# A change to a kernel

A Trainium2 kernel in Tile. Each change is traced through the code before it is run; then its result is given, and at the end why.

## The inputs

From the reference program:

~~~python
D_MODEL = 1024
BATCH = 1
SEQ = 1024
DEPTH = 1
CHUNK = 64
Q_BLOCK = 128
MIX = D_MODEL
W_LRU = MIX // 2
LRU_BLOCKS = 8
LRU_BW = W_LRU // LRU_BLOCKS
LRU_C = 8.0
CONV_A = 4
SB_HEADS = 4
SB_DH = MIX // 4 // SB_HEADS
SB_W = SB_HEADS * SB_DH
DF_HEADS = 4
DF_DV = MIX // 4 // DF_HEADS
DF_DQK = DF_DV // 2
DF_W = DF_HEADS * DF_DV
D_FF = ((8 * D_MODEL // 3 + 255) // 256) * 256
CONV_FF = 3
EPS = 1e-6
IN_SIZES = [W_LRU, W_LRU, SB_W, SB_W, SB_W, DF_W, DF_W, DF_W]
P_IN = sum(IN_SIZES)
kernel_name = 'hybrid_rglru_stickbreak_diffattn_convffn'
_drawn_inputs = setup_inputs
def setup_inputs(seed: int = 0) -> dict:
    key = jax.random.key(seed)
    ks = jax.random.split(key, 24)
    f32 = jnp.float32
    def nrm(k, shape, fan_in):
        return jax.random.normal(k, shape, f32) * (fan_in ** -0.5)
    def gain(k, shape):
        return 1.0 + 0.02 * jax.random.normal(k, shape, f32)
    def small(k, shape):
        return 0.01 * jax.random.normal(k, shape, f32)
    a_c = jax.random.uniform(ks[8], (DEPTH, W_LRU), f32, minval=0.9, maxval=0.999)
    a_base = a_c ** (1.0 / LRU_C)
    return {
        'x': jax.random.normal(ks[0], (BATCH, SEQ, D_MODEL), f32),
        'norm1_g': gain(ks[1], (DEPTH, D_MODEL)),
        'w_in': nrm(ks[2], (DEPTH, D_MODEL, P_IN), D_MODEL),
        'conv_a_w': nrm(ks[3], (DEPTH, CONV_A, W_LRU), CONV_A),
        'conv_a_b': small(ks[4], (DEPTH, W_LRU)),
        'w_rgate': nrm(ks[5], (DEPTH, LRU_BLOCKS, LRU_BW, LRU_BW), LRU_BW),
        'b_rgate': small(ks[6], (DEPTH, W_LRU)),
        'w_igate': nrm(ks[7], (DEPTH, LRU_BLOCKS, LRU_BW, LRU_BW), LRU_BW),
        'b_igate': small(ks[9], (DEPTH, W_LRU)),
        'lru_lambda': jnp.log(a_base) - jnp.log1p(-a_base),
        'lam_q1': 0.1 * jax.random.normal(ks[10], (DEPTH, DF_DQK), f32),
        'lam_k1': 0.1 * jax.random.normal(ks[11], (DEPTH, DF_DQK), f32),
        'lam_q2': 0.1 * jax.random.normal(ks[12], (DEPTH, DF_DQK), f32),
        'lam_k2': 0.1 * jax.random.normal(ks[13], (DEPTH, DF_DQK), f32),
        'subln_g': gain(ks[14], (DEPTH, DF_DV)),
        'w_out': nrm(ks[15], (DEPTH, MIX, D_MODEL), MIX),
        'norm2_g': gain(ks[16], (DEPTH, D_MODEL)),
        'w_ff_up': nrm(ks[17], (DEPTH, D_MODEL, 2 * D_FF), D_MODEL),
        'conv_ff_w': nrm(ks[18], (DEPTH, CONV_FF, 2 * D_FF), CONV_FF),
        'conv_ff_b': small(ks[19], (DEPTH, 2 * D_FF)),
        'w_ff_down': nrm(ks[20], (DEPTH, D_FF, D_MODEL), D_FF),
        'final_g': gain(ks[21], (D_MODEL,)),
    }
def setup_inputs(seed=0):
    import zlib
    import numpy as np
    out = dict(_drawn_inputs(seed))
    spreads = {}
    factors = {'norm1_g': 2.986,
     'b_rgate': 31.432,
     'b_igate': 30.299,
     'lam_q2': 200.0,
     'subln_g': 26.122,
     'norm2_g': 4.36,
     'conv_ff_b': 23.028,
     'final_g': 20.753,
     'conv_a_b': 3.01}
    for name, (base, spread) in spreads.items():
        noise = np.random.default_rng([zlib.crc32(name.encode()), seed]).standard_normal(out[name].shape)
        drawn = base * np.exp(spread * noise) if base else spread * noise
        out[name] = __import__('jax').numpy.asarray(drawn.astype(out[name].dtype))
    for name, factor in factors.items():
        out[name] = (out[name] * factor).astype(out[name].dtype)
    return out
~~~

## The kernel

This version passes the check below.

~~~python
from contextlib import ExitStack
import concourse.bass as bass
import concourse.tile as tile
from concourse import bass_utils, mybir
from concourse.masks import make_identity
from concourse._compat import with_exitstack
F32 = mybir.dt.float32
F32R = mybir.dt.float32r
I32 = mybir.dt.int32
AF = mybir.ActivationFunctionType
ALU = mybir.AluOpType
PSUM = bass.MemoryType.PSUM
DRAM = bass.MemoryType.DRAM
P = 128
S = 1024
D = 1024
KT = D // P
HALF = 512
EPS = 1e-6
D_FF = 2816
NF = D_FF // P
LRU_C = 8.0
DF_SCALE = 32.0 ** -0.5
SB_SCALE = 64.0 ** -0.5
SLOPES = [2.0 ** (-2.0 * (h + 1)) for h in range(4)]
NEG = -1.0e30
LAM_INIT = 0.8 - 0.6 * 1.0
FILL_0 = 8.0
FILL_D = 2.6
FILL_S = 2.6
@with_exitstack
def hybrid_trunk(ctx: ExitStack, tc: tile.TileContext, x, norm1_g, w_in, conv_a_w, conv_a_b,
                 w_rgate, b_rgate, w_igate, b_igate, lru_lambda, lam_q1, lam_k1, lam_q2, lam_k2,
                 subln_g, w_out, norm2_g, w_ff_up, conv_ff_w, conv_ff_b, w_ff_down, final_g, out):
    nc = tc.nc
    V, A, G, T = nc.vector, nc.scalar, nc.gpsimd, nc.tensor
    const = ctx.enter_context(tc.tile_pool(name="const", bufs=1))
    small = ctx.enter_context(tc.tile_pool(name="small", bufs=4))
    big = ctx.enter_context(tc.tile_pool(name="big", bufs=6))
    wst = ctx.enter_context(tc.tile_pool(name="wst", bufs=2))
    dram = ctx.enter_context(tc.tile_pool(name="dram", bufs=1, space=DRAM))
    ps2 = ctx.enter_context(tc.tile_pool(name="ps2", bufs=2, space=PSUM))
    bc = ExitStack()
    ps1 = bc.enter_context(tc.tile_pool(name="ps1", bufs=1, space=PSUM))
    def b16(name, shape=(P, 8, HALF)):
        return big.tile(list(shape), F32R, tag="b16", name=name)
    def two_banks(name):
        return ps2.tile([P, S], F32, tag="two", name=name)
    def bank_t(name):
        return ps1.tile([P, HALF], F32, tag="tp", name=name, bufs=2)
    jobs = []
    job_no = {}
    dma_done = [0]
    split_done = [0]
    parts = {}
    raws = {}
    def add_cols(name, w2d, c0):
        job_no[name] = len(jobs)
        jobs.append((name, w2d[:, c0:c0 + P].rearrange("(k p) c -> p k c", p=P), True, None))
    def add_row(name, w2d, k, dst=None):
        job_no[name] = len(jobs)
        jobs.append((name, w2d[k * P:(k + 1) * P, :], False, dst))
    def load_to(n):
        while dma_done[0] < min(n, len(jobs)):
            name, src, cols, _ = jobs[dma_done[0]]
            shape = [P, 8, P] if cols else [P, D]
            raw = wst.tile(shape, F32, tag="wraw", name=f"raw_{name}")
            nc.sync.dma_start(raw, src)
            raws[dma_done[0]] = raw
            dma_done[0] += 1
    def split_to(n):
        load_to(n)
        while split_done[0] < min(n, len(jobs)):
            i = split_done[0]
            name, src, cols, dst = jobs[i]
            shape = [P, 8, P] if cols else [P, D]
            if dst is None:
                hi = wst.tile(shape, F32R, tag="whi", name=f"hi_{name}")
                lo = wst.tile(shape, F32R, tag="wlo", name=f"lo_{name}")
            else:
                hi, lo = dst()
            raw = raws.pop(i)
            A.copy(hi, raw)
            V.tensor_tensor(lo, raw, hi, ALU.subtract)
            parts[name] = (hi, lo)
            split_done[0] += 1
    def weights(name):
        n = job_no[name]
        split_to(n + 1)
        load_to(n + 2)
        return parts.pop(name)
    def ahead(name, more=1):
        n = job_no[name]
        split_to(n + 1 + more)
        load_to(n + 3)
    FT = {}
    for p in range(2):
        FT[f"dk{p}"], FT[f"dq{p}"], FT[f"dv{p}"] = 2048 + P * p, 1792 + P * p, 2304 + P * p
        FT[f"sk{p}"], FT[f"sq{p}"], FT[f"sv{p}"] = 1280 + P * p, 1024 + P * p, 1536 + P * p
    for c in range(4):
        FT[f"xa{c}"], FT[f"ya{c}"] = P * c, 512 + P * c
    first = ["xa0", "ya0", "dk0", "dq0", "dv0"]
    later = ["dk1", "dq1", "dv1", "xa1", "sk0", "sq0", "sv0", "ya1", "sk1", "sq1", "sv1", "xa2",
             "ya2", "xa3", "ya3"]
    for nm in first + later:
        add_cols(nm, w_in[0], FT[nm])
    STREAM = [6, 0, 1, 7]
    KEEP = [4, 2, 3, 5]
    kept = {}
    keep_dst = {}
    for grp in range(4):
        for kt in STREAM:
            add_row(f"wo{grp}_{kt}", w_out[0], kt)
        if grp == 0:
            for kt in KEEP:
                add_row(f"wo{grp}_{kt}", w_out[0], kt, lambda kt=kt: keep_dst["f"](kt))
    NG = NF // 2
    dws = {}
    def down_dst(f):
        g, q = f // 2, f % 2
        if q == 0:
            dws[g] = b16(f"dw_{g}", (P, 2, 2, D))
        return dws[g][:, q, 0, :], dws[g][:, q, 1, :]
    for g in range(NG + 1):
        if g < NG:
            for f in (2 * g, 2 * g + 1):
                add_cols(f"u{f}", w_ff_up[0], f * P)
                add_cols(f"u{NF + f}", w_ff_up[0], (NF + f) * P)
        if g > 0:
            for f in (2 * g - 2, 2 * g - 1):
                add_row(f"wd{f}", w_ff_down[0], f, lambda f=f: down_dst(f))
    ident = const.tile([P, P], F32, name="ident")
    make_identity(nc, ident)
    zero = const.tile([P, P], F32, name="zero")
    bones = const.tile([P, P], F32, name="bones")
    pcol = const.tile([P, 32], F32, name="pcol")
    fcol = const.tile([P, 4 * 44], F32, name="fcol")
    gsub = const.tile([P, 1], F32, name="gsub")
    nlam = const.tile([P, 1], F32, name="nlam")
    spc = const.tile([P, 8], F32, name="spc")
    dfs = const.tile([P, 2], F32, name="dfs")
    caw = lambda k, c: pcol[:, 4 * k + c:4 * k + c + 1]
    cab = lambda c: pcol[:, 16 + c:17 + c]
    brg = lambda c: pcol[:, 20 + c:21 + c]
    big_b = lambda c: pcol[:, 24 + c:25 + c]
    ffw = lambda k, f: fcol[:, 44 * k + f:44 * k + f + 1]
    ffb = lambda f: fcol[:, 132 + f:133 + f]
    def rsqrt_col(ss, scale):
        v = small.tile([P, 1], F32, tag="rv", name="rv")
        y = small.tile([P, 1], F32, tag="ry", name="ry")
        q = small.tile([P, 1], F32, tag="rq", name="rq")
        V.tensor_scalar(v, ss, scale, EPS, ALU.mult, ALU.add)
        A.activation(y, v, AF.Sqrt)
        V.reciprocal(y, y)
        V.scalar_tensor_tensor(q, y, y, v, ALU.mult, ALU.mult)
        V.tensor_scalar(q, q, -0.5, 1.5, ALU.mult, ALU.add)
        V.tensor_tensor(y, y, q, ALU.mult)
        return y
    def transpose_split(hn, hh, hl, t):
        q = (t % 4) * P
        for j in range(2):
            ps = bank_t(f"tp_{t}_{j}").rearrange("p (a b) -> p a b", a=4)
            for k in range(4):
                T.transpose(out=ps[:, k, :], in_=hn[:, (4 * j + k) * P:(4 * j + k + 1) * P], identity=ident)
            h = hh[:, 4 * j:4 * j + 4, q:q + P]
            A.copy(h, ps)
            V.tensor_tensor(hl[:, 4 * j:4 * j + 4, q:q + P], ps, h, ALU.subtract)
    def normed(xt, gb, hn, t):
        ss = small.tile([P, 1], F32, tag="ss", name="ss")
        A.activation(hn, xt, AF.Square, accum_out=ss)
        r = rsqrt_col(ss, 1.0 / D)
        V.scalar_tensor_tensor(hn, xt, r, gb, ALU.mult, ALU.mult)
    qk_dram = {}
    mix_dram = {}
    att_stack = ExitStack()
    att = att_stack.enter_context(tc.tile_pool(name="att", bufs=1))
    def at4(name):
        return att.tile([P, S + 8], F32, tag="at", name=name, bufs=5)
    def lr(name):
        return att.tile([P, S + 8], F32, tag="lr", name=name, bufs=5)
    def c2(name, dt=F32R):
        return att.tile([P, HALF], dt, tag="c2", name=name, bufs=8)
    gb1 = att.tile([P, S], F32, tag="o", name="gb1")
    xts = []
    for t in range(8):
        xt = (lr if t < 5 else at4)(f"x1_{t}")[:, 0:D]
        nc.sync.dma_start(xt, x[0, t * P:(t + 1) * P, :])
        if t == 0:
            nc.sync.dma_start(gb1, norm1_g.broadcast_to([P, D]))
        if t == 2:
            load_to(2)
        xts.append(xt)
    hTh = [b16("hTh0"), b16("hTh1")]
    hTl = [b16("hTl0"), b16("hTl1")]
    def mm3(ps, hi, lo, k, h, cs):
        T.matmul(ps, lhsT=hi[:, k, :], rhs=hTh[h][:, k, cs], start=(k == 0), stop=False)
        T.matmul(ps, lhsT=hi[:, k, :], rhs=hTl[h][:, k, cs], start=False, stop=False)
        T.matmul(ps, lhsT=lo[:, k, :], rhs=hTh[h][:, k, cs], start=False, stop=(k == KT - 1))
    def setup():
        G.memset(zero, 0.0)
        G.memset(bones, 0.0)
        G.memset(bones[0:64, 0:64], 1.0)
        G.memset(bones[64:128, 64:128], 1.0)
        for h in range(4):
            G.memset(dfs[64 * (h % 2):64 * (h % 2) + 64, h // 2:h // 2 + 1], DF_SCALE / SLOPES[h])
        prow = c2("prow", F32)[0:32, 0:P]
        r0 = 0
        for t, n in ((conv_a_w, 16), (conv_a_b, 4), (b_rgate, 4), (b_igate, 4), (lru_lambda, 4)):
            flat = t.rearrange("a b c -> (a b c)") if len(t.shape) == 3 else t.rearrange("a b -> (a b)")
            nc.sync.dma_start(prow[r0:r0 + n, :], flat.rearrange("(r p) -> r p", p=P))
            r0 += n
        pt = bank_t("pt")
        T.transpose(out=pt[:, 0:32], in_=prow, identity=ident[0:32, 0:32])
        V.tensor_copy(pcol, pt[:, 0:32])
        for hh in range(2):
            nc.sync.dma_start(gsub[64 * hh:64 * hh + 64, :], subln_g.rearrange("a d -> d a"))
        V.tensor_scalar(gsub, gsub, 1.0 - LAM_INIT, None, ALU.mult)
        wk = c2("wk", F32)
        lq = wk[:, 0:128].rearrange("p (a b) -> p a b", a=4)
        for j, t in enumerate((lam_q1, lam_k1, lam_q2, lam_k2)):
            nc.sync.dma_start(lq[:, j, :], t.broadcast_to([P, 32]))
        lprod = wk[:, 128:192].rearrange("p (a b) -> p a b", a=2)
        ls = wk[:, 192:194]
        V.tensor_tensor(lprod, lq[:, 0::2, :], lq[:, 1::2, :], ALU.mult)
        V.tensor_reduce(ls, lprod, mybir.AxisListType.X, ALU.add)
        A.activation(ls, ls, AF.Exp)
        V.tensor_tensor(nlam, ls[:, 1:2], ls[:, 0:1], ALU.subtract)
        V.tensor_scalar(nlam, nlam, -LAM_INIT, None, ALU.add)
        lam = pcol[:, 28:32]
        nl, ab, z, z2, po = (wk[:, 200 + 8 * j:204 + 8 * j] for j in range(5))
        V.tensor_scalar(nl, lam, -1.0, None, ALU.mult)
        V.tensor_tensor(ab, lam, nl, ALU.min)
        A.activation(ab, ab, AF.Exp)
        V.tensor_scalar(z, ab, 2.0, None, ALU.add)
        V.reciprocal(z, z)
        V.tensor_tensor(z, z, ab, ALU.mult)
        V.tensor_tensor(z2, z, z, ALU.mult)
        V.memset(po, 1.0 / 15.0)
        for n in (13, 11, 9, 7, 5, 3, 1):
            V.tensor_tensor(po, po, z2, ALU.mult)
            V.tensor_scalar(po, po, 1.0 / n, None, ALU.add)
        V.tensor_tensor(po, po, z, ALU.mult)
        V.tensor_scalar(po, po, 2.0, None, ALU.mult)
        V.tensor_scalar(nl, nl, 0.0, None, ALU.max)
        V.tensor_tensor(po, po, nl, ALU.add)
        V.tensor_scalar(spc[:, 0:4], po, -LRU_C, None, ALU.mult)
        V.tensor_scalar(spc[:, 4:8], po, LRU_C, None, ALU.mult)
    def setup_ff():
        cfw = conv_ff_w.rearrange("a b (r p) -> (a b r) p", p=P)
        cfb = conv_ff_b.rearrange("a (r p) -> (a r) p", p=P)
        for j in range(2):
            frow = c2(f"frow{j}", F32)[0:88, 0:P]
            if j == 0:
                nc.sync.dma_start(frow, cfw[0:88])
            else:
                nc.sync.dma_start(frow[0:44], cfw[88:132])
                nc.sync.dma_start(frow[44:88], cfb)
            pf = bank_t(f"pf{j}")
            T.transpose(out=pf[:, 0:88], in_=frow, identity=ident[0:88, 0:88])
            V.tensor_copy(fcol[:, 88 * j:88 * j + 88], pf[:, 0:88])
    tab = att.tile([P, S], F32, name="tab")
    def setup_tab():
        tabi = at4("tabi")[:, 0:S].bitcast(I32)
        G.iota(tabi, pattern=[[-1, S]], base=896, channel_multiplier=1)
        V.tensor_copy(tab, tabi)
        V.scalar_tensor_tensor(tab, tab, -1.0, tab, ALU.mult, ALU.min)
        G.memset(tab[0:64, S - 64:S], NEG)
    def spill(key, n, scale):
        feats = P // n
        dt = dram.tile([n, 2, feats, S], F32, name=f"d_{key}")
        qk_dram[key] = dt
        def consume(h, ps):
            cs = slice(h * HALF, (h + 1) * HALF)
            hi = c2(f"sh_{key}_{h}")
            lo = c2(f"sl_{key}_{h}")
            src = ps
            if scale is not None:
                src = c2(f"sf_{key}_{h}", F32)
                A.activation(src, ps, AF.Identity, scale=scale)
            A.copy(hi, src)
            V.tensor_tensor(lo, src, hi, ALU.subtract)
            nc.sync.dma_start(dt[:, 0, :, cs], hi.bitcast(F32))
            nc.sync.dma_start(dt[:, 1, :, cs], lo.bitcast(F32))
        return consume
    vts = {}
    def values(key):
        def consume(h, ps):
            if h == 0:
                vts[key] = att.tile([P, 8, 2, 2, 64], F32R, tag="vt", name=f"v_{key}", bufs=2)
            vt = vts[key]
            sf = c2(f"vf_{key}_{h}", F32)
            A.copy(sf, ps)
            tp = bank_t(f"vp_{key}_{h}")
            tpv = tp.rearrange("p (a b c) -> p a b c", a=4, b=2)
            for tb in range(4):
                T.transpose(out=tp[:, tb * P:(tb + 1) * P], in_=sf[:, tb * P:(tb + 1) * P], identity=ident)
            hi = vt[:, 4 * h:4 * h + 4, :, 0, :]
            A.copy(hi, tpv)
            V.tensor_tensor(vt[:, 4 * h:4 * h + 4, :, 1, :], tpv, hi, ALU.subtract)
        return consume
    lru = {}
    def branch_x(c):
        def consume(h, ps):
            if h == 0:
                lru[c] = {"xa": lr(f"xa_{c}")}
                G.memset(lru[c]["xa"][:, 0:3], 0.0)
            A.copy(lru[c]["xa"][:, 3 + h * HALF:3 + (h + 1) * HALF], ps)
            if h == 1:
                recur_gates(c)
        return consume
    def branch_y(c):
        def consume(h, ps):
            if h == 0:
                lru[c]["ya"] = lr(f"ya_{c}")
            A.copy(lru[c]["ya"][:, h * HALF:(h + 1) * HALF], ps)
            if h == 1:
                recur_scan(c)
        return consume
    def recur_gates(c):
        st = lru[c]
        xa = st["xa"]
        xc = lr(f"xc_{c}")[:, 0:S]
        A.activation(xc, xa[:, 3:3 + S], AF.Identity, bias=cab(c), scale=caw(3, c))
        for k in (2, 1, 0):
            V.scalar_tensor_tensor(xc, xa[:, k:k + S], caw(k, c), xc, ALU.mult, ALU.add)
        wg = []
        for nm, w in (("r", w_rgate), ("i", w_igate)):
            raw = c2(f"g{nm}_{c}", F32)
            G.memset(raw[:, 0:P], 0.0)
            for b in range(2):
                nc.sync.dma_start(raw[64 * b:64 * b + 64, 64 * b:64 * b + 64], w[0, 2 * c + b])
            gh = att.tile([P, P], F32R, tag="gw", name=f"gh{nm}_{c}", bufs=4)
            gl = att.tile([P, P], F32R, tag="gw", name=f"gl{nm}_{c}", bufs=4)
            V.tensor_copy(gh, raw[:, 0:P])
            V.tensor_tensor(gl, raw[:, 0:P], gh, ALU.subtract)
            wg.append((gh, gl))
        st["r"] = lr(f"r_{c}")[:, 0:S]
        st["i"] = lr(f"i_{c}")[:, 0:S]
        for h in range(2):
            cs = slice(h * HALF, (h + 1) * HALF)
            xh = c2(f"xh_{c}_{h}")
            xl = c2(f"xl_{c}_{h}")
            A.copy(xh, xc[:, cs])
            V.tensor_tensor(xl, xc[:, cs], xh, ALU.subtract)
            for nm, (gh, gl), b in (("r", wg[0], brg(c)), ("i", wg[1], big_b(c))):
                gp = bank_t(f"gp{nm}_{c}_{h}")
                T.matmul(gp, lhsT=gh, rhs=xh, start=True, stop=False)
                T.matmul(gp, lhsT=gh, rhs=xl, start=False, stop=False)
                T.matmul(gp, lhsT=gl, rhs=xh, start=False, stop=True)
                A.activation(st[nm][:, cs], gp, AF.Sigmoid, bias=b)
        V.tensor_tensor(st["i"], st["i"], xc, ALU.mult)
    def recur_scan(c):
        st = lru[c]
        r, i, ya = st["r"], st["i"], st["ya"][:, 0:S]
        a = lr(f"a_{c}")[:, 0:S]
        th = lr(f"th_{c}")[:, 0:S]
        A.activation(a, r, AF.Exp, scale=spc[:, c:c + 1])
        A.activation(th, r, AF.Tanh, scale=spc[:, 4 + c:5 + c])
        V.tensor_tensor(r, a, a, ALU.mult)
        V.scalar_tensor_tensor(th, r, 1.0, th, ALU.add, ALU.mult)
        A.activation(th, th, AF.Sqrt)
        A.activation(ya, ya, AF.Gelu_apprx_tanh)
        V.tensor_tensor(i, i, th, ALU.mult)
        V.tensor_tensor_scan(th, a, i, 0.0, ALU.mult, ALU.add)
        V.tensor_tensor(th, th, ya, ALU.mult)
        store_mixed(c, th, f"a{c}")
        lru.pop(c)
    def store_mixed(kt, o, name):
        md = dram.tile([2, P, S], F32, name=f"m_{kt}")
        mix_dram[kt] = md
        for h in range(2):
            cs = slice(h * HALF, (h + 1) * HALF)
            hi = c2(f"mh_{name}_{h}")
            lo = c2(f"ml_{name}_{h}")
            A.copy(hi, o[:, cs])
            V.tensor_tensor(lo, o[:, cs], hi, ALU.subtract)
            nc.sync.dma_start(md[0, :, cs], hi.bitcast(F32))
            nc.sync.dma_start(md[1, :, cs], lo.bitcast(F32))
    consumers = {}
    for p in range(2):
        consumers[f"dk{p}"] = spill(f"dk{p}", 4, None)
        consumers[f"dq{p}"] = spill(f"dq{p}", 4, dfs[:, p:p + 1])
        consumers[f"dv{p}"] = values(f"dv{p}")
        consumers[f"sk{p}"] = spill(f"sk{p}", 2, None)
        consumers[f"sq{p}"] = spill(f"sq{p}", 2, None)
        consumers[f"sv{p}"] = values(f"sv{p}")
    for c in range(4):
        consumers[f"xa{c}"] = branch_x(c)
        consumers[f"ya{c}"] = branch_y(c)
    def project(name, early=False):
        hi, lo = weights(name)
        for h in range(2):
            if early:
                ps = two_banks(f"pj_{name}_{h}")[:, 0:HALF]
            else:
                ps = ps1.tile([P, HALF], F32, tag="pj", name=f"pj_{name}_{h}")
            for k in range(KT):
                mm3(ps, hi, lo, k, h, slice(0, HALF))
                if h == 0 and k == 5:
                    ahead(name)
                if k == KT - 1:
                    consumers[name](h, ps)
                yield
    done = set(first)
    def all_projections():
        for nm in later:
            yield from project(nm)
            done.add(nm)
    filler = all_projections()
    debt = [0.0]
    PIECE = 0.65
    def fill(us):
        debt[0] += us
        while debt[0] > 0:
            debt[0] -= PIECE
            if next(filler, "end") == "end":
                debt[0] = 0.0
                return
    def need(*names):
        while not all(n in done for n in names):
            next(filler)
    q0 = {}
    hn1 = {}
    def norm1(t):
        hn1[t] = at4(f"hn1_{t}")[:, 0:D]
        normed(xts[t], gb1, hn1[t], t)
    norm1(0)
    for tp in range(4):
        for t in (2 * tp, 2 * tp + 1):
            if t < 7:
                norm1(t + 1)
            transpose_split(hn1[t], hTh[t // 4], hTl[t // 4], t)
        if tp == 0:
            w0 = weights(first[0])
            ahead(first[0])
            w1 = weights(first[1])
            q0 = {first[0]: (w0, two_banks("pq0")), first[1]: (w1, two_banks("pq1"))}
        for nm in first[:2]:
            (hi, lo), ps = q0[nm]
            for k in range(KT):
                mm3(ps[:, tp * 256:(tp + 1) * 256], hi, lo, k, tp // 2,
                    slice((tp % 2) * 256, (tp % 2) * 256 + 256))
    setup()
    setup_tab()
    ahead(first[1])
    consumers[first[0]](0, q0[first[0]][1][:, 0:HALF])
    consumers[first[0]](1, q0[first[0]][1][:, HALF:S])
    consumers[first[1]](0, q0[first[1]][1][:, 0:HALF])
    consumers[first[1]](1, q0[first[1]][1][:, HALF:S])
    for nm in first[2:]:
        for _ in project(nm, early=True):
            pass
    setup_ff()
    def scores(ps, W, mms):
        Wr = (W + 255) // 256 * 256
        for c0 in range(0, Wr, 512):
            n = min(512, Wr - c0)
            for m, (l, r) in enumerate(mms):
                T.matmul(ps[:, c0:c0 + n], lhsT=l, rhs=r[:, c0:c0 + n], start=(m == 0), stop=(m == len(mms) - 1))
    stacks = {}
    def load_stack(kind, h):
        p, hh = h // 2, h % 2
        st = b16(f"st_{kind}{h}", (P, 4, S))
        stacks[kind, h] = st
        dqt, dkt = qk_dram[f"{kind}q{p}"], qk_dram[f"{kind}k{p}"]
        if kind == "d":
            for sub in range(2):
                e = 2 * hh + sub
                nc.sync.dma_start(st[:, 2 * sub, :].bitcast(F32),
                                  dqt[e:e + 1].rearrange("a h p t -> a (h p) t").broadcast_to([2, 64, S]))
                for hl in range(2):
                    nc.sync.dma_start(st[64 * hl:64 * hl + 64, 2 * sub + 1, :].bitcast(F32),
                                      dkt[e:e + 1, hl].broadcast_to([2, 32, S]))
        else:
            nc.sync.dma_start(st[:, 0, :].bitcast(F32), dqt[hh:hh + 1].rearrange("a h p t -> (a h p) t"))
            for hl in range(2):
                nc.sync.dma_start(st[:, 1 + hl, :].bitcast(F32), dkt[hh:hh + 1, hl].broadcast_to([2, 64, S]))
    def part_a(kind, h, i):
        W = P * (i + 1)
        st = stacks[kind, h]
        if kind == "d":
            mx = small.tile([P, 2], F32, tag="mx", name=f"mx_{h}_{i}")
            sm = small.tile([P, 2], F32, tag="sm", name=f"sm_{h}_{i}")
            es = []
            for sub in range(2):
                ps = two_banks(f"sd_{h}_{i}_{sub}")
                scores(ps, W, [(st[:, 2 * sub, i * P:(i + 1) * P], st[:, 2 * sub + 1, :])])
                e = at4(f"e_{h}_{i}_{sub}")
                V.tensor_tensor_reduce(e[:, 0:W], ps[:, 0:W], tab[:, S - W:S], SLOPES[h], 3.0 * NEG,
                                       ALU.add, ALU.max, mx[:, sub:sub + 1])
                V.tensor_scalar(mx[:, sub:sub + 1], mx[:, sub:sub + 1], -1.0, None, ALU.mult)
                A.activation(e[:, 0:W], e[:, 0:W], AF.Exp, bias=mx[:, sub:sub + 1], accum_out=sm[:, sub:sub + 1])
                es.append(e)
            return es, sm
        ps = two_banks(f"ss_{h}_{i}")
        q = st[:, 0, i * P:(i + 1) * P]
        scores(ps, W, [(q, st[:, 1, :]), (q, st[:, 2, :])])
        gam = at4(f"gam_{h}_{i}")
        bet = at4(f"bet_{h}_{i}")
        A.activation(gam[:, 0:W], ps[:, 0:W], AF.Sigmoid, scale=-SB_SCALE)
        A.activation(bet[:, 0:W], ps[:, 0:W], AF.Sigmoid, scale=SB_SCALE)
        for t, fv in ((gam, 1.0), (bet, 0.0)):
            G.affine_select(out=t[:, W - P:W], in_=t[:, W - P:W], pattern=[[-1, P]],
                            compare_op=ALU.is_ge, fill=fv, base=-1, channel_multiplier=1)
        G.memset(gam[:, W:W + 1], 1.0)
        return gam, bet
    def part_b(kind, h, i, held):
        W = P * (i + 1)
        if kind == "d":
            es, sm = held
            V.reciprocal(sm, sm)
            V.tensor_tensor(sm[:, 1:2], sm[:, 1:2], nlam, ALU.mult)
            V.tensor_scalar(es[1][:, 0:W], es[1][:, 0:W], sm[:, 1:2], None, ALU.mult)
            V.scalar_tensor_tensor(es[0][:, 0:W], es[0][:, 0:W], sm[:, 0:1], es[1][:, 0:W], ALU.mult, ALU.add)
            return es[0]
        gam, bet = held
        V.tensor_tensor_scan(gam[:, 0:W][:, ::-1], gam[:, 0:W][:, ::-1], gam[:, 0:W][:, ::-1],
                             1.0, ALU.mult, ALU.bypass)
        V.tensor_tensor(bet[:, 0:W], bet[:, 0:W], gam[:, 1:W + 1], ALU.mult)
        return bet
    def weighted(ptiles, vt, hh, j, o, name):
        av = ps1.tile([P, 256], F32, tag="av", name=f"av_{name}")
        held = None
        def gather(c, hi, lo):
            for kb in range(2):
                vv = vt[:, 2 * c + kb, hh, :, :].rearrange("p a b -> p (a b)")
                T.matmul(av, lhsT=vv, rhs=hi[:, kb, :], start=(c == 0 and kb == 0), stop=False)
                T.matmul(av, lhsT=vv, rhs=lo[:, kb, :], start=False, stop=(c == j and kb == 1))
        for c in range(j + 1):
            tp = bank_t(f"pt_{name}_{c}").rearrange("p (a b c) -> p a b c", a=2, b=2)
            for kb in range(2):
                for qi in range(2):
                    src = zero if (c == j and kb == 1 and qi == 0) else \
                        ptiles[qi][:, (2 * c + kb) * P:(2 * c + kb + 1) * P]
                    T.transpose(out=tp[:, kb, qi, :], in_=src, identity=ident)
            hi = c2(f"ph_{name}_{c}").rearrange("p (a b) -> p a b", a=2)
            lo = c2(f"pl_{name}_{c}").rearrange("p (a b) -> p a b", a=2)
            tpv = tp.rearrange("p a b c -> p a (b c)")
            A.copy(hi, tpv)
            V.tensor_tensor(lo, tpv, hi, ALU.subtract)
            if held is not None:
                gather(*held)
            held = (c, hi, lo)
            yield
        yield
        gather(*held)
        mine = slice(64 * hh, 64 * hh + 64)
        other = slice(64 - 64 * hh, 128 - 64 * hh)
        sh = c2(f"sh_{name}", F32)
        A.copy(sh[mine, 0:256], av[other])
        V.tensor_tensor(o[mine, 256 * j:256 * j + 256], av[mine], sh[mine, 0:256], ALU.add)
    def sub_norm(p, o):
        for c in range(2):
            cs = slice(c * HALF, (c + 1) * HALF)
            sq = c2(f"sq_{p}_{c}", F32)
            A.activation(sq, o[:, cs], AF.Square)
            ps = bank_t(f"ssq_{p}_{c}")
            T.matmul(ps, lhsT=bones, rhs=sq, start=True, stop=True)
            v = c2(f"nv_{p}_{c}", F32)
            y = c2(f"ny_{p}_{c}", F32)
            V.tensor_scalar(v, ps, 1.0 / 64, EPS, ALU.mult, ALU.add)
            A.activation(y, v, AF.Ln)
            A.activation(y, y, AF.Exp, scale=-0.5)
            V.tensor_tensor(sq, y, y, ALU.mult)
            V.tensor_tensor(sq, sq, v, ALU.mult)
            V.tensor_scalar(sq, sq, -0.5, 1.5, ALU.mult, ALU.add)
            V.tensor_tensor(y, y, sq, ALU.mult)
            V.scalar_tensor_tensor(o[:, cs], o[:, cs], gsub, y, ALU.mult, ALU.mult)
        store_mixed(6 + p, o, f"d{p}")
    heads = [("d", h) for h in range(4)] + [("s", h) for h in range(4)]
    tiles = [(kind, h, i) for kind, h in heads for i in range(8)]
    outs = {}
    mixed = {}
    def finish(kind, h, j):
        p = h // 2
        if (kind, h) == ("s", 3):
            cs = slice(256 * j, 256 * j + 256)
            if j % 2 == 0:
                mixed[j // 2] = (b16(f"mh{j // 2}"), b16(f"ml{j // 2}"))
            mh, ml = mixed[j // 2]
            ms = slice((j % 2) * 256, (j % 2) * 256 + 256)
            A.copy(mh[:, 5, ms], outs[kind, p][:, cs])
            V.tensor_tensor(ml[:, 5, ms], outs[kind, p][:, cs], mh[:, 5, ms], ALU.subtract)
        elif j == 3 and h % 2 == 1:
            if kind == "d":
                sub_norm(p, outs[kind, p])
            else:
                store_mixed(4 + p, outs[kind, p], f"s{p}")
    def steps(gen, n):
        for _ in range(n):
            if next(gen, "end") == "end":
                return
    load_stack("d", 0)
    load_stack("d", 1)
    held = {}
    probs = {}
    pending = None
    RATE = {"d": FILL_D, "s": FILL_S}
    fill(FILL_0)
    held[0] = part_a(*tiles[0])
    for n, (kind, h, i) in enumerate(tiles):
        p, hh, j = h // 2, h % 2, i // 2
        r = RATE[kind] * (0.5 + 0.5 * (i + 1) / 4.5)
        if i == 0:
            if hh == 0:
                outs[kind, p] = None
        fill(0.35 * r)
        if pending is not None:
            gen, fin_args, nst = pending
            steps(gen, (nst + 1) // 2 if i % 2 == 0 else 99)
            if i % 2 == 1:
                finish(*fin_args)
                pending = None
        if n + 1 < len(tiles):
            k2, h2, i2 = tiles[n + 1]
            if i2 == 0:
                need(f"{k2}k{h2 // 2}", f"{k2}q{h2 // 2}", f"{k2}v{h2 // 2}")
                if (k2, h2) not in stacks:
                    load_stack(k2, h2)
            if i2 == 4:
                hn_ = heads.index((k2, h2)) + 1
                if hn_ < 8 and heads[hn_] not in stacks:
                    k3, h3 = heads[hn_]
                    need(f"{k3}k{h3 // 2}", f"{k3}q{h3 // 2}")
                    load_stack(k3, h3)
        fill(0.3 * r)
        probs[i % 2] = part_b(kind, h, i, held.pop(n))
        if n + 1 < len(tiles):
            held[n + 1] = part_a(*tiles[n + 1])
        fill(0.35 * r)
        if i % 2 == 1:
            if outs[kind, p] is None:
                outs[kind, p] = att.tile([P, S], F32, tag="o", name=f"o_{kind}{p}")
            pending = (weighted([probs[0], probs[1]], vts[f"{kind}v{p}"], hh, j, outs[kind, p], f"{kind}{h}_{j}"),
                       (kind, h, j), j + 2)
    while next(filler, "end") != "end":
        pass
    gen, fin_args, _ = pending
    steps(gen, 99)
    finish(*fin_args)
    for h in range(2):
        mh, ml = mixed[h]
        cs = slice(h * HALF, (h + 1) * HALF)
        for kt in STREAM + KEEP[:-1]:
            nc.sync.dma_start(mh[:, kt, :].bitcast(F32), mix_dram[kt][0, :, cs])
            nc.sync.dma_start(ml[:, kt, :].bitcast(F32), mix_dram[kt][1, :, cs])
    att_stack.close()
    fin = ctx.enter_context(tc.tile_pool(name="fin", bufs=1))
    acc = [fin.tile([P, D], F32, name=f"acc_{t}") for t in range(8)]
    tmp_stack = ExitStack()
    tmp = tmp_stack.enter_context(tc.tile_pool(name="tmpc", bufs=1))
    keep_dst["f"] = lambda kt: (tmp.tile([P, D], F32R, name=f"kh_{kt}"), tmp.tile([P, D], F32R, name=f"kl_{kt}"))
    gb2 = tmp.tile([P, D], F32, name="gb2")
    nc.sync.dma_start(gb2, norm2_g.broadcast_to([P, D]))
    for t in range(8):
        nc.sync.dma_start(acc[t], x[0, t * P:(t + 1) * P, :])
    h2h, h2l = [None, None], [None, None]
    hns = {}
    def norm2(t):
        hn = tmp.tile([P, D], F32, tag="hn", name=f"hn2_{t}", bufs=2)
        normed(acc[t], gb2, hn, t)
        hns[t] = hn
    def norm2_t(t):
        if t % 4 == 0:
            h2h[t // 4], h2l[t // 4] = b16(f"h2h{t // 4}"), b16(f"h2l{t // 4}")
        transpose_split(hns.pop(t), h2h[t // 4], h2l[t // 4], t)
    for grp in range(4):
        toks = (2 * grp, 2 * grp + 1)
        pss = {t: two_banks(f"oc_{t}") for t in toks}
        for ki, kt in enumerate(STREAM + KEEP):
            if kt in kept:
                hi, lo = kept[kt]
            else:
                nm = f"wo{grp}_{kt}"
                hi, lo = weights(nm)
                ahead(nm)
                if kt in KEEP:
                    kept[kt] = (hi, lo)
            for t in toks:
                mh, ml = mixed[t // 4]
                tsl = slice((t % 4) * P, (t % 4 + 1) * P)
                for n in range(2):
                    ns = slice(n * HALF, (n + 1) * HALF)
                    T.matmul(pss[t][:, ns], lhsT=mh[:, kt, tsl], rhs=hi[:, ns], start=(ki == 0), stop=False)
                    T.matmul(pss[t][:, ns], lhsT=mh[:, kt, tsl], rhs=lo[:, ns], start=False, stop=False)
                    T.matmul(pss[t][:, ns], lhsT=ml[:, kt, tsl], rhs=hi[:, ns], start=False, stop=(ki == 7))
            if ki == 3 and grp > 0:
                for t in (2 * grp - 2, 2 * grp - 1):
                    norm2_t(t)
        for t in toks:
            V.tensor_tensor(acc[t], acc[t], pss[t], ALU.add)
            norm2(t)
    def up_half(ps, hi, lo, h):
        for k in range(KT):
            hs = slice(h * HALF, (h + 1) * HALF)
            T.matmul(ps[:, hs], lhsT=hi[:, k, :], rhs=h2h[h][:, k, :], start=(k == 0), stop=False)
            T.matmul(ps[:, hs], lhsT=hi[:, k, :], rhs=h2l[h][:, k, :], start=False, stop=False)
            T.matmul(ps[:, hs], lhsT=lo[:, k, :], rhs=h2h[h][:, k, :], start=False, stop=(k == KT - 1))
    wa = weights("u0")
    pa = two_banks("up_0")
    up_half(pa, *wa, 0)
    ahead("u0")
    wb = weights(f"u{NF}")
    pb_ = two_banks(f"up_{NF}")
    up_half(pb_, *wb, 0)
    for t in (6, 7):
        norm2_t(t)
    up_half(pa, *wa, 1)
    up_half(pb_, *wb, 1)
    ahead(f"u{NF}")
    tmp_stack.close()
    bc.close()
    ff = ctx.enter_context(tc.tile_pool(name="ff", bufs=1))
    psd = ctx.enter_context(tc.tile_pool(name="psd", bufs=2, space=PSUM))
    early = {0: pa, NF: pb_}
    def up(f):
        if f in early:
            ps = early.pop(f)
        else:
            hi, lo = weights(f"u{f}")
            ps = two_banks(f"up_{f}")
            up_half(ps, hi, lo, 0)
            ahead(f"u{f}", 2 if (f >= NF and f % 2 == 1 and f > NF + 1) else 1)
            up_half(ps, hi, lo, 1)
        cv = ff.tile([P, S], F32, tag="cv", name=f"cv_{f}", bufs=4)
        A.activation(cv, ps, AF.Identity, bias=ffb(f), scale=ffw(2, f))
        for k in (1, 0):
            d = 2 - k
            V.scalar_tensor_tensor(cv[:, d:], ps[:, 0:S - d], ffw(k, f), cv[:, d:], ALU.mult, ALU.add)
        return cv
    def gated(f):
        ga = up(f)
        A.activation(ga, ga, AF.Silu)
        va = up(NF + f)
        V.tensor_tensor(va, va, ga, ALU.mult)
        gh = ff.tile([P, S], F32R, tag="g", name=f"gh_{f}", bufs=6)
        gl = ff.tile([P, S], F32R, tag="g", name=f"gl_{f}", bufs=6)
        A.copy(gh, va)
        V.tensor_tensor(gl, va, gh, ALU.subtract)
        return gh, gl
    gfin = ff.tile([P, D], F32, name="gfin")
    nc.sync.dma_start(gfin, final_g.rearrange("(a d) -> a d", a=1).broadcast_to([P, D]))
    def down(g, gs, last):
        for q in range(2):
            weights(f"wd{2 * g + q}")
        dw = dws.pop(g)
        for t in range(8):
            ts_ = slice(t * P, (t + 1) * P)
            ps = psd.tile([P, D], F32, tag="dn", name=f"dn_{g}_{t}")
            for n in range(2):
                ns = slice(n * HALF, (n + 1) * HALF)
                for q in range(2):
                    gh, gl = gs[q]
                    T.matmul(ps[:, ns], lhsT=gh[:, ts_], rhs=dw[:, q, 0, ns], start=(q == 0), stop=False)
                    T.matmul(ps[:, ns], lhsT=gh[:, ts_], rhs=dw[:, q, 1, ns], start=False, stop=False)
                    T.matmul(ps[:, ns], lhsT=gl[:, ts_], rhs=dw[:, q, 0, ns], start=False, stop=(q == 1))
            V.tensor_tensor(acc[t], acc[t], ps, ALU.add)
            if t == 4 and not last:
                ahead(f"wd{2 * g + 1}")
            if last:
                ss = small.tile([P, 1], F32, tag="ss", name="ss")
                o = ff.tile([P, D], F32, tag="cv", name=f"o_{t}", bufs=4)
                A.activation(o, acc[t], AF.Square, accum_out=ss)
                r = rsqrt_col(ss, 1.0 / D)
                V.scalar_tensor_tensor(o, acc[t], r, gfin, ALU.mult, ALU.mult)
                nc.sync.dma_start(out[0, t * P:(t + 1) * P, :], o)
    prev = None
    for g in range(NG):
        gs = [gated(f) for f in (2 * g, 2 * g + 1)]
        if prev is not None:
            down(*prev, False)
        prev = (g, gs)
    down(*prev, True)
_INS = ['x', 'norm1_g', 'w_in', 'conv_a_w', 'conv_a_b', 'w_rgate', 'b_rgate', 'w_igate', 'b_igate',
        'lru_lambda', 'lam_q1', 'lam_k1', 'lam_q2', 'lam_k2', 'subln_g', 'w_out', 'norm2_g',
        'w_ff_up', 'conv_ff_w', 'conv_ff_b', 'w_ff_down', 'final_g']
_OUTS = [((1, 1024, 1024), 'float32')]
def kernel(**inputs):
    import numpy as _np
    import concourse.bacc as _bacc
    import concourse.tile as _tile
    from concourse import mybir as _mybir
    from concourse.bass_utils import run_bass_kernel_spmd as _run
    nc = _bacc.Bacc("TRN2", target_bir_lowering=False, num_devices=1)
    arrays, args = {}, []
    for name in _INS:
        a = _np.ascontiguousarray(inputs[name])
        arrays[f"in_{name}_dram"] = a
        args.append(nc.dram_tensor(f"in_{name}_dram", a.shape, _mybir.dt.from_np(a.dtype), kind="ExternalInput").ap())
    for i, (shape, dtype) in enumerate(_OUTS):
        dt = _mybir.dt.from_np(_np.dtype(dtype))
        args.append(nc.dram_tensor(f"out_{i}_dram", shape, dt, kind="ExternalOutput").ap())
    with _tile.TileContext(nc) as tc:
        hybrid_trunk(tc, *args)
    r = _run(nc, [arrays], core_ids=[0])
    return r.results[0]["out_0_dram"]
~~~

## The check

Each version is built for the chip and then run in the instruction-level simulator with its race detector on. The run must end, and the outputs must be finite and agree with the reference within bounds. A version can fail by a data race, a semaphore race, a deadlock, NaN or inf, wrong values, a read of memory that it has not written, or a refusal by the build. The simulator fills memory that was never written with NaN and refuses most reads of bytes that still belong to an earlier tile. Tile gives a tile its slot at its first write; tiles of one tag take their slots in the order in which the code first writes them, while other ready work may be reordered; a deadlock over slots is found when the kernel is built.

## Change 1, to the kernel above

~~~diff
--- before.py
+++ after.py
@@ -25,6 +25,7 @@
 SLOPES = [2.0 ** (-2.0 * (h + 1)) for h in range(4)]
 NEG = -1.0e30
 LAM_INIT = 0.8 - 0.6 * 1.0
+RSQRT_SEED = 0x5F3759DF
 FILL_0 = 8.0
 FILL_D = 2.6
 FILL_S = 2.6
@@ -100,7 +101,7 @@
     for c in range(4):
         FT[f"xa{c}"], FT[f"ya{c}"] = P * c, 512 + P * c
     first = ["xa0", "ya0", "dk0", "dq0", "dv0"]
-    later = ["dk1", "dq1", "dv1", "xa1", "sk0", "sq0", "sv0", "ya1", "sk1", "sq1", "sv1", "xa2",
+    later = ["dk1", "dq1", "dv1", "sk0", "sq0", "sv0", "xa1", "ya1", "sk1", "sq1", "sv1", "xa2",
              "ya2", "xa3", "ya3"]
     for nm in first + later:
         add_cols(nm, w_in[0], FT[nm])
@@ -155,6 +156,19 @@
         V.scalar_tensor_tensor(q, y, y, v, ALU.mult, ALU.mult)
         V.tensor_scalar(q, q, -0.5, 1.5, ALU.mult, ALU.add)
         V.tensor_tensor(y, y, q, ALU.mult)
+        return y
+    def rsqrt_bits(ss, n, scale):
+        v = small.tile([P, n], F32, tag="bv", name="bv", bufs=2)
+        y = small.tile([P, n], F32, tag="by", name="by", bufs=2)
+        q = small.tile([P, n], F32, tag="bq", name="bq", bufs=2)
+        V.tensor_scalar(v, ss, scale, EPS, ALU.mult, ALU.add)
+        V.tensor_scalar(q.bitcast(I32), v.bitcast(I32), 1, None, ALU.logical_shift_right)
+        V.tensor_scalar(y.bitcast(I32), q.bitcast(I32), -1, RSQRT_SEED, ALU.mult, ALU.add)
+        for _ in range(3):
+            V.tensor_tensor(q, y, y, ALU.mult)
+            V.tensor_tensor(q, q, v, ALU.mult)
+            V.tensor_scalar(q, q, -0.5, 1.5, ALU.mult, ALU.add)
+            V.tensor_tensor(y, y, q, ALU.mult)
         return y
     def transpose_split(hn, hh, hl, t):
         q = (t % 4) * P
@@ -374,8 +388,8 @@
             lo = c2(f"ml_{name}_{h}")
             A.copy(hi, o[:, cs])
             V.tensor_tensor(lo, o[:, cs], hi, ALU.subtract)
-            nc.sync.dma_start(md[0, :, cs], hi.bitcast(F32))
-            nc.sync.dma_start(md[1, :, cs], lo.bitcast(F32))
+            nc.gpsimd.dma_start(md[0, :, cs], hi.bitcast(F32))
+            nc.gpsimd.dma_start(md[1, :, cs], lo.bitcast(F32))
     consumers = {}
     for p in range(2):
         consumers[f"dk{p}"] = spill(f"dk{p}", 4, None)
@@ -418,7 +432,8 @@
                 return
     def need(*names):
         while not all(n in done for n in names):
-            next(filler)
+            if next(filler, "end") == "end":
+                return
     q0 = {}
     hn1 = {}
     def norm1(t):
@@ -475,7 +490,7 @@
             nc.sync.dma_start(st[:, 0, :].bitcast(F32), dqt[hh:hh + 1].rearrange("a h p t -> (a h p) t"))
             for hl in range(2):
                 nc.sync.dma_start(st[:, 1 + hl, :].bitcast(F32), dkt[hh:hh + 1, hl].broadcast_to([2, 64, S]))
-    def part_a(kind, h, i):
+    def part_a(kind, h, i, n):
         W = P * (i + 1)
         st = stacks[kind, h]
         if kind == "d":
@@ -491,7 +506,10 @@
                 V.tensor_scalar(mx[:, sub:sub + 1], mx[:, sub:sub + 1], -1.0, None, ALU.mult)
                 A.activation(e[:, 0:W], e[:, 0:W], AF.Exp, bias=mx[:, sub:sub + 1], accum_out=sm[:, sub:sub + 1])
                 es.append(e)
-            return es, sm
+                if sub == 0:
+                    yield
+            held[n] = (es, sm)
+            return
         ps = two_banks(f"ss_{h}_{i}")
         q = st[:, 0, i * P:(i + 1) * P]
         scores(ps, W, [(q, st[:, 1, :]), (q, st[:, 2, :])])
@@ -503,7 +521,8 @@
             G.affine_select(out=t[:, W - P:W], in_=t[:, W - P:W], pattern=[[-1, P]],
                             compare_op=ALU.is_ge, fill=fv, base=-1, channel_multiplier=1)
         G.memset(gam[:, W:W + 1], 1.0)
-        return gam, bet
+        held[n] = (gam, bet)
+        yield
     def part_b(kind, h, i, held):
         W = P * (i + 1)
         if kind == "d":
@@ -550,67 +569,79 @@
         A.copy(sh[mine, 0:256], av[other])
         V.tensor_tensor(o[mine, 256 * j:256 * j + 256], av[mine], sh[mine, 0:256], ALU.add)
     def sub_norm(p, o):
+        ss = bank_t(f"ssq_{p}")
         for c in range(2):
             cs = slice(c * HALF, (c + 1) * HALF)
             sq = c2(f"sq_{p}_{c}", F32)
             A.activation(sq, o[:, cs], AF.Square)
-            ps = bank_t(f"ssq_{p}_{c}")
-            T.matmul(ps, lhsT=bones, rhs=sq, start=True, stop=True)
-            v = c2(f"nv_{p}_{c}", F32)
-            y = c2(f"ny_{p}_{c}", F32)
-            V.tensor_scalar(v, ps, 1.0 / 64, EPS, ALU.mult, ALU.add)
-            A.activation(y, v, AF.Ln)
-            A.activation(y, y, AF.Exp, scale=-0.5)
-            V.tensor_tensor(sq, y, y, ALU.mult)
-            V.tensor_tensor(sq, sq, v, ALU.mult)
-            V.tensor_scalar(sq, sq, -0.5, 1.5, ALU.mult, ALU.add)
-            V.tensor_tensor(y, y, sq, ALU.mult)
-            V.scalar_tensor_tensor(o[:, cs], o[:, cs], gsub, y, ALU.mult, ALU.mult)
+            for b in range(4):
+                q = 4 * c + b
+                T.matmul(ss[:, 2 * q:2 * q + 2], lhsT=sq[:, b * P:(b + 1) * P], rhs=bones[:, 0:65:64],
+                         start=True, stop=True)
+        y = rsqrt_bits(ss[:, 0:16], 16, 1.0 / 64)
+        yield
+        for c in range(2):
+            cs = slice(c * HALF, (c + 1) * HALF)
+            bc_ = c2(f"bc_{p}_{c}", F32)
+            V.tensor_copy(bc_.rearrange("p (q h d) -> p q h d", q=4, h=2),
+                          y[:, 8 * c:8 * c + 8].rearrange("p (q h) -> p q h", h=2).unsqueeze(3)
+                          .broadcast_to([P, 4, 2, 64]))
+            ps = bank_t(f"rb_{p}_{c}")
+            for b in range(4):
+                T.transpose(out=ps[:, b * P:(b + 1) * P], in_=bc_[:, b * P:(b + 1) * P], identity=ident)
+            V.scalar_tensor_tensor(o[:, cs], o[:, cs], gsub, ps, ALU.mult, ALU.mult)
+            yield
         store_mixed(6 + p, o, f"d{p}")
     heads = [("d", h) for h in range(4)] + [("s", h) for h in range(4)]
     tiles = [(kind, h, i) for kind, h in heads for i in range(8)]
     outs = {}
     mixed = {}
+    late = []
+    def load_mixed():
+        for g in range(2):
+            mixed[g] = (b16(f"mh{g}"), b16(f"ml{g}"))
+        for g in range(2):
+            for kt in STREAM + KEEP[:-1]:
+                if kt in mix_dram:
+                    load_mixed_tile(g, kt)
+                else:
+                    late.append(kt)
+    def load_mixed_tile(g, kt):
+        mh, ml = mixed[g]
+        cs = slice(g * HALF, (g + 1) * HALF)
+        nc.sync.dma_start(mh[:, kt, :].bitcast(F32), mix_dram[kt][0, :, cs])
+        nc.sync.dma_start(ml[:, kt, :].bitcast(F32), mix_dram[kt][1, :, cs])
     def finish(kind, h, j):
         p = h // 2
         if (kind, h) == ("s", 3):
             cs = slice(256 * j, 256 * j + 256)
-            if j % 2 == 0:
-                mixed[j // 2] = (b16(f"mh{j // 2}"), b16(f"ml{j // 2}"))
             mh, ml = mixed[j // 2]
             ms = slice((j % 2) * 256, (j % 2) * 256 + 256)
             A.copy(mh[:, 5, ms], outs[kind, p][:, cs])
             V.tensor_tensor(ml[:, 5, ms], outs[kind, p][:, cs], mh[:, 5, ms], ALU.subtract)
         elif j == 3 and h % 2 == 1:
             if kind == "d":
-                sub_norm(p, outs[kind, p])
+                extra.append(sub_norm(p, outs[kind, p]))
             else:
                 store_mixed(4 + p, outs[kind, p], f"s{p}")
-    def steps(gen, n):
-        for _ in range(n):
-            if next(gen, "end") == "end":
-                return
     load_stack("d", 0)
     load_stack("d", 1)
     held = {}
     probs = {}
     pending = None
-    RATE = {"d": FILL_D, "s": FILL_S}
+    extra = []
+    def drain(gen):
+        for _ in gen:
+            pass
+    def tile_a(n):
+        if n >= len(tiles):
+            return
+        kind, h, i = tiles[n]
+        yield from part_a(kind, h, i, n)
     fill(FILL_0)
-    held[0] = part_a(*tiles[0])
+    drain(tile_a(0))
     for n, (kind, h, i) in enumerate(tiles):
         p, hh, j = h // 2, h % 2, i // 2
-        r = RATE[kind] * (0.5 + 0.5 * (i + 1) / 4.5)
-        if i == 0:
-            if hh == 0:
-                outs[kind, p] = None
-        fill(0.35 * r)
-        if pending is not None:
-            gen, fin_args, nst = pending
-            steps(gen, (nst + 1) // 2 if i % 2 == 0 else 99)
-            if i % 2 == 1:
-                finish(*fin_args)
-                pending = None
         if n + 1 < len(tiles):
             k2, h2, i2 = tiles[n + 1]
             if i2 == 0:
@@ -623,12 +654,38 @@
                     k3, h3 = heads[hn_]
                     need(f"{k3}k{h3 // 2}", f"{k3}q{h3 // 2}")
                     load_stack(k3, h3)
-        fill(0.3 * r)
-        probs[i % 2] = part_b(kind, h, i, held.pop(n))
-        if n + 1 < len(tiles):
-            held[n + 1] = part_a(*tiles[n + 1])
-        fill(0.35 * r)
+        if (kind, h, i) == ("s", 3, 2):
+            need(*later)
+            load_mixed()
+        if i == 0 and hh == 0:
+            outs[kind, p] = None
+        pieces = []
+        if pending is not None:
+            gen, fin_args, nst = pending
+            if i % 2 == 0:
+                pieces += [gen] * ((nst + 1) // 2)
+            else:
+                pieces += [gen] * (nst // 2 + 1)
+        if extra:
+            pieces.append(extra[0])
+        nxt = tile_a(n + 1)
+        sched = []
+        k = len(pieces)
+        sched += pieces[:k // 2] + ["b"] + [nxt] + pieces[k // 2:] + [nxt, nxt]
+        r = (FILL_D if kind == "d" else FILL_S) * (0.5 + 0.5 * (i + 1) / 4.5) / len(sched)
+        for pc_ in sched:
+            if pc_ == "b":
+                probs[i % 2] = part_b(kind, h, i, held.pop(n))
+            elif next(pc_, "end") == "end":
+                if extra and pc_ is extra[0]:
+                    extra.pop(0)
+                continue
+            fill(r)
         if i % 2 == 1:
+            if pending is not None:
+                gen, fin_args, _ = pending
+                drain(gen)
+                finish(*fin_args)
             if outs[kind, p] is None:
                 outs[kind, p] = att.tile([P, S], F32, tag="o", name=f"o_{kind}{p}")
             pending = (weighted([probs[0], probs[1]], vts[f"{kind}v{p}"], hh, j, outs[kind, p], f"{kind}{h}_{j}"),
@@ -636,14 +693,12 @@
     while next(filler, "end") != "end":
         pass
     gen, fin_args, _ = pending
-    steps(gen, 99)
+    drain(gen)
     finish(*fin_args)
-    for h in range(2):
-        mh, ml = mixed[h]
-        cs = slice(h * HALF, (h + 1) * HALF)
+    for g in range(2):
         for kt in STREAM + KEEP[:-1]:
-            nc.sync.dma_start(mh[:, kt, :].bitcast(F32), mix_dram[kt][0, :, cs])
-            nc.sync.dma_start(ml[:, kt, :].bitcast(F32), mix_dram[kt][1, :, cs])
+            if kt in late:
+                load_mixed_tile(g, kt)
     att_stack.close()
     fin = ctx.enter_context(tc.tile_pool(name="fin", bufs=1))
     acc = [fin.tile([P, D], F32, name=f"acc_{t}") for t in range(8)]
@@ -652,8 +707,6 @@
     keep_dst["f"] = lambda kt: (tmp.tile([P, D], F32R, name=f"kh_{kt}"), tmp.tile([P, D], F32R, name=f"kl_{kt}"))
     gb2 = tmp.tile([P, D], F32, name="gb2")
     nc.sync.dma_start(gb2, norm2_g.broadcast_to([P, D]))
-    for t in range(8):
-        nc.sync.dma_start(acc[t], x[0, t * P:(t + 1) * P, :])
     h2h, h2l = [None, None], [None, None]
     hns = {}
     def norm2(t):
@@ -684,6 +737,9 @@
                     T.matmul(pss[t][:, ns], lhsT=mh[:, kt, tsl], rhs=hi[:, ns], start=(ki == 0), stop=False)
                     T.matmul(pss[t][:, ns], lhsT=mh[:, kt, tsl], rhs=lo[:, ns], start=False, stop=False)
                     T.matmul(pss[t][:, ns], lhsT=ml[:, kt, tsl], rhs=hi[:, ns], start=False, stop=(ki == 7))
+            if ki == 1:
+                for t in toks:
+                    nc.sync.dma_start(acc[t], x[0, t * P:(t + 1) * P, :])
             if ki == 3 and grp > 0:
                 for t in (2 * grp - 2, 2 * grp - 1):
                     norm2_t(t)
~~~

### Trace

1. The diff in order.
 - `RSQRT_SEED` is added. `later` moves `xa1` behind `sv0`, which changes the job order and the use of tag `lr`.
 - `rsqrt_bits` is new: `small` tags `bv`, `by`, `bq`, two slots each.
 - `store_mixed` moves its DMAs to the GpSimd queue.
 - `need` returns when the filler ends.
 - `part_a` becomes a generator that writes `held[n]`. Tag `at` has 5 slots.
 - `sub_norm` becomes a generator using tags `tp` and `c2`, and reading and writing `o`.
 - `load_mixed` is new: four `b16` tiles, taken at ("s",3,2). `late` collects the rest.
 - The main loop now interleaves `pieces`, `"b"`, `nxt` and `extra`. `finish` moves to the end of odd tiles.
 - The `acc[t]` loads move into the output groups, at `ki == 1`.

2. Project order. `ya1` reads `lru[1]["ya"]`, made inside `lru[1]`, and `xa1` still precedes it. `first + later` drives `add_cols`, and `later` drives `all_projections`, so the jobs and their use agree. `recur_gates` and `recur_scan` keep their order per channel, so the order of `lr` tiles within a channel is the same. Closed.

3. `rsqrt_bits`. `v` comes from PSUM `ss[:, 0:16]`, one PSUM input. The shift is a bit operation on 32-bit lanes.
 `q * -1 + RSQRT_SEED` runs in fp32, and the Trainium skill's VectorE page says integers are exact only below 2^24. Near 1.6e9 the rounding is some 64 units of the bit pattern, about 1e-5 relative in the seed. Three Newton steps from a seed good to a few percent absorb that. `y` stays positive. No wrong value arises here.

4. `sub_norm` algebra. The matmul has `lhsT=sq[:, b*P:(b+1)*P]` (K = 128 features, M = 128 tokens) and `rhs=bones[:, 0:65:64]`, i.e. columns 0 and 64. Column 0 is one on partitions 0..63, column 64 on 64..127.
 With q = 4c+b, the output fills `ss[:, 2q:2q+2]`, so 16 columns are written before `rsqrt_bits` reads 16.
 Each matmul has `start=True` in the same bank. The PSUM page says that clears bits and not data, and no group is left open, so earlier columns survive.
 `bc_` repeats y over 64 d values, and the transpose turns tokens into columns, matching `o[:, cs]`. The values are right.

5. Tag `at`, 5 slots. At an odd "d" tile: the previous pair A and B, then C, then es0 and es1 of this tile, five in all. `part_b` frees es1; the first `next(nxt)` takes one. The second sub follows `pieces[k // 2:]`; any remaining transposes of A and B stand in `pieces[:k // 2]`.
 For "s", `gam` and `bet` are both taken in the first step: A, B, C, D, gam, bet make six. Does this lock? `bet` waits for A or B; their last transposes come earlier in code and need only `tp` and `c2`, not `at`. Being other ready work, they may go first. It delays, but shows no cycle by itself.

6. Count of `weighted` steps. For pair j the generator yields j+1 times in the loop and once more, then ends: j+3 calls. Even tiles give (j+3)//2 calls, odd ones (j+2)//2+1. For j = 0: 1+2 = 3. For j = 1: 2+2 = 4. For j = 3: 3+3 = 6. So the last call, with `gather(*held)`, `sh` and the write of `o`, falls in the odd tile's `sched`.

7. Tag `o`. `outs[kind, p] = att.tile([P, S], F32, tag="o", ...)` has no `bufs`, and the pool is `bufs=1`. One slot serves gb1, o_d0, o_d1, o_s0, o_s1. Is the last access of o_d0 still before the first write of o_d1?
 - Pair (d,1,3) becomes pending at h=1, i=7. It runs in h=2, i=0 and i=1. At the end of i=1 `finish("d",1,3)` runs `extra.append(sub_norm(0, o_d0))`; no instruction of it is issued yet. Then o_d1 is created and pair (d,2,0) becomes pending.
 - h=2, i=2: pieces = [gen, extra]. Extra call 1: squares, matmuls, rsqrt.
 - i=3: pieces = [gen, gen, extra], sched = [gen, b, nxt, gen, extra, nxt, nxt]. The second gen is call 3 of pair j=0, so `V.tensor_tensor(o[mine, ...], av[mine], ...)` is o_d1's first write. Extra call 2 comes after it and still reads and writes o_d0.
 - i=4: extra call 3, the second half of o_d0.
 - i=5: extra call 4, `store_mixed(6, o_d0)`, which reads o_d0 in `A.copy(hi, o[:, cs])`.
 So o_d1's first write stands before three groups of o_d0 accesses. In the kernel before the change `sub_norm` ran whole inside `finish`, ahead of that write.

8. Can the later o_d0 work overtake the blocked write? The blocked add also reads `av`, and tag `av` has one slot (`ps1` has `bufs=1`). So av of (d,2,0) stays taken, and the gathers of (d,2,1) cannot start.
 Extra calls 2 and 3 need `tp`, which the weighted copies release without `av`. Their `bc_` tiles need `c2`: held there are sh of j=0 and later ph/pl of j=1, at most 2+2+1 = 5 of 8. Those calls can overtake.

9. Extra call 4. It takes `c2` tiles `mh_d0_0`, `ml_d0_0` and so on. Pair j=1 has 4 calls: two in i=4, two in i=5. In i=5 sched = [gen, b, nxt, gen, extra, nxt, nxt], and the second gen is the last call: `gather(*held)`, then `sh = c2(...)` with `A.copy(sh[mine, 0:256], av[other])`. So sh of (d,2,1) is a `c2` tile first written in code before `mh_d0_0`.
 Tiles of one tag are first written in code order, so `mh_d0_0` must wait for that sh. The chain:
 - the copy into sh of (d,2,1) needs av of (d,2,1);
 - that av needs the slot of av of (d,2,0);
 - that one is released by the add into o_d1;
 - the add needs the single `o` slot, held by o_d0;
 - o_d0 is released after `store_mixed` reads it;
 - that read writes `mh_d0_0`, which stands behind sh of (d,2,1).
 The chain closes on itself. It does not depend on timing.

10. Does the filler break it? `fill` only adds `c2` tiles; it frees neither `o` nor `av`. Nor does the drain help: it comes later in code. Finding: a cycle over slots of `o`, `av` and `c2`.

11. The remaining places. `load_mixed` at ("s",3,2): `b16` holds stacks s2 and s3, and four more make six of six; s2's last score use precedes. At that point `mix_dram[4]` was stored at the end of ("s",2,1), and kt 6 and 7 earlier; rows 0..3 follow `need(*later)`. `late` stays empty or is reloaded at the end.
 The `acc[t]` loads precede `V.tensor_tensor(acc[t], acc[t], pss[t], ALU.add)`. The GpSimd DMAs keep tracked dependencies, and their dtypes match. No fault there.

12. Weighing. Values and operands show no fault; the `at` overrun of step 5 only delays. The slot cycle of step 9 holds on every schedule that keeps same-tag write order, and it is met when the build schedules the kernel. The forecast is a deadlock, found at the build.

Verdict before the run: it deadlocks (chance of passing: 6 in 100).

### Result

The version deadlocked.

~~~text
DeadlockException: Deadlock detected!
Tile o_d1_1844 (needed by I-1940, InstTensorTensor from kernel.py::570) is waiting for a slot of tag 'o' of pool 'att' (bufs=1); all of that tag's slots are held by o_d0_1047.
Tile hi_xa1_2423 (needed by I-2425, InstTensorCopy from kernel.py::84) is waiting for a slot of tag 'whi' of pool 'wst' (bufs=2); all of that tag's slots are held by hi_sq0_1769, hi_sv0_2147.
Tile raw_sk1_2639 (needed by I-2640, InstDMACopy from kernel.py::69) is waiting for a slot of tag 'wraw' of pool 'wst' (bufs=2); all of that tag's slots are held by raw_xa1_2151, raw_ya1_2427.
Tile av_d2_1_1959 (needed by I-1997, InstMatmult from kernel.py::546) is waiting for a slot of tag 'av' of pool 'ps1' (bufs=1); all of that tag's slots are held by av_d2_0_1845.
Tile pt_d2_2_2_2124 (needed by I-2125, InstMatmult from kernel.py::554) is waiting for a slot of tag 'tp' of pool 'ps1' (bufs=2); all of that tag's slots are held by pt_d2_2_0_2073, pt_d2_2_1_2101.
Tile pj_sq0_1_2208 (needed by I-2209, InstMatmult from kernel.py::210) is waiting for a slot of tag 'pj' of pool 'ps1' (bufs=1); all of that tag's slots are held by pj_sq0_0_2041.
Tile e_3_0_1_2173 (needed by I-2174, InstCustomDveAnt from kernel.py::504) is waiting for a slot of tag 'at' of pool 'att' (bufs=5); all of that tag's slots are held by e_2_4_0_1930, e_2_5_0_1981, e_2_6_0_2037, e_2_7_0_2097, e_3_0_0_2157.
Tile sd_3_1_1_2238 (needed by I-2239, InstMatmult from kernel.py::474) is waiting for a slot of tag 'two' of pool 'ps2' (bufs=2); all of that tag's slots are held by sd_3_0_1_2171, sd_3_1_0_2202.
If the tiles on a line above must be live at the same time, raise bufs= for their tag or give some of them another tag.
  line 849, in kernel: with _tile.TileContext(nc) as tc:
~~~

## Trying a fix

Steps 7 and 9 found this: o_d1_1844, needed by I-1940 at line 570, waits for the one `o` slot that o_d0_1047 holds, and av_d2_1_1959 waits behind av_d2_0_1845. The repair must issue all four `sub_norm` calls before that add.

~~~diff
--- before.py
+++ after.py
@@ -668,5 +668,5 @@
                 pieces += [gen] * (nst // 2 + 1)
         if extra:
-            pieces.append(extra[0])
+            pieces += [extra[0]] * 4
         nxt = tile_a(n + 1)
         sched = []
~~~

All four calls now stand in tile i=2, the last one ending the generator and popping it; the next `o` tile is first written in i=3. A second `o` slot would cost 4096 bytes per partition, with roughly 2 KiB left. The tags `tp` and `c2` carry a denser burst, with at most two `c2` tiles held by the pair. The risk left is a hidden fault, such as `at` needing a sixth slot in the "s" heads, or a wrong value never yet simulated. Chance of passing: 75 in 100.

The patched version passed the check.

The pass confirms that the cycle is gone and, for the simulator, that no second fault lay behind it; the patched version was not run on a chip. The patch cures the fault by code order and keeps the generator. It gives up the spread of `sub_norm` over four tiles. "must issue all four `sub_norm` calls before that add" is too strong: a second slot for `o`, space allowing, would also open the cycle.

## Why change 1 failed

Two rules from the check's text decide the case: a tile gets its slot at its first write, and tiles of one tag are first written in code order. So the late reads of o_d0 must not also queue behind work that needs o_d1. The message prints the waits on `o` and `av`; the link through `c2` is read from the code, as step 9 does.

On a chip. The build stops while the instructions are being ordered, so no program exists and nothing reaches a chip.

The trace in hindsight. The forecast was right, by the real cause. Steps 7 and 9 decide it and hold when recounted.

A step is false. Step 10: "`fill` only adds `c2` tiles". It also takes `pj` tiles, projection weights in `whi`, `wlo` and `wraw`, and `tp`, `lr`, `gw` and `vt` tiles; the message lists pj_sq0_1, hi_xa1 and raw_sk1. Its conclusion stands, since none frees `o` or `av`.

The patched version keeps the `at` pressure of step 5, the bit seed of step 3 and `load_mixed` of step 11, so its pass closes those doubts for the simulator.

To carry over. When a helper is turned into a generator spread over later iterations, find, for each tile it still uses, the later first write that will need that tile's slot. Check that its last call comes earlier in code, or that nothing the call waits for, through a tag's write order, a slot or data, waits in turn for that write.
